# Sync-engine step of the projection phase: ordering the weight-unit load after the transposed-activation stores

A Trainium2 kernel in raw Bass, reviewed for correctness before it was run.

## The reference

~~~python
import math
import jax, jax.numpy as jnp
from jax import lax
import numpy as np
D_MODEL = 1024
BATCH = 1
SEQ = 4096
DEPTH = 1
A_HEADS = 8
A_KV_HEADS = 2
A_HEAD_DIM = 64
A_WIDTH = A_HEADS * A_HEAD_DIM
A_KV_WIDTH = A_KV_HEADS * A_HEAD_DIM
WINDOW = 128
BLOCK = 128
ROPE_THETA = 500000.0
ROPE_DIM = A_HEAD_DIM // 4
B_HEADS = 4
B_KEY_DIM = 64
B_VAL_DIM = 128
B_KEY_WIDTH = B_HEADS * B_KEY_DIM
B_WIDTH = B_HEADS * B_VAL_DIM
B_GATE_RANK = 16
B_GATE_TEMP = 16.0
B_CHUNK = 64
NORM_EPS = 1e-6
NEG_BIG = -1e30
IN_SPLITS = (A_WIDTH, A_KV_WIDTH, A_KV_WIDTH, A_WIDTH,
             B_KEY_WIDTH, B_KEY_WIDTH, B_WIDTH, B_WIDTH, B_GATE_RANK,
             D_MODEL, D_MODEL)
D_IN = 2 * A_WIDTH + 2 * A_KV_WIDTH + 2 * B_KEY_WIDTH + 2 * B_WIDTH + B_GATE_RANK + 2 * D_MODEL
kernel_name = "hybrid_swa_sink_gla_gated_merge"
def rms_norm(x, g):
    xf = x.astype(jnp.float32)
    y = xf * lax.rsqrt(jnp.mean(xf * xf, axis=-1, keepdims=True) + NORM_EPS)
    return (y * g.astype(jnp.float32)).astype(x.dtype)
def partial_rope(t, positions):
    half = ROPE_DIM // 2
    inv_freq = jnp.exp(-math.log(ROPE_THETA) * jnp.arange(half, dtype=jnp.float32) * (2.0 / ROPE_DIM))
    ang = positions.astype(jnp.float32)[..., None] * inv_freq
    cos = jnp.cos(ang)[:, :, None, :]
    sin = jnp.sin(ang)[:, :, None, :]
    tr = t[..., :ROPE_DIM].astype(jnp.float32)
    t1, t2 = tr[..., :half], tr[..., half:]
    rot = jnp.concatenate([t1 * cos - t2 * sin, t2 * cos + t1 * sin], axis=-1)
    return jnp.concatenate([rot.astype(t.dtype), t[..., ROPE_DIM:]], axis=-1)
def sliding_window_gqa_sinks(q, k, v, sinks):
    b, s = q.shape[0], q.shape[1]
    nb = s // BLOCK
    grp = A_HEADS // A_KV_HEADS
    qb = q.reshape(b, nb, BLOCK, A_KV_HEADS, grp, A_HEAD_DIM).astype(jnp.float32)
    kb = k.reshape(b, nb, BLOCK, A_KV_HEADS, A_HEAD_DIM).astype(jnp.float32)
    vb = v.reshape(b, nb, BLOCK, A_KV_HEADS, A_HEAD_DIM).astype(jnp.float32)
    def with_prev(t):
        prev = jnp.pad(t[:, :-1], ((0, 0), (1, 0), (0, 0), (0, 0), (0, 0)))
        return jnp.concatenate([prev, t], axis=2)
    kw, vw = with_prev(kb), with_prev(vb)
    scores = jnp.einsum('bnqhgd,bnkhd->bnhgqk', qb, kw) * (A_HEAD_DIM ** -0.5)
    qi = jnp.arange(BLOCK)[:, None]
    kj = jnp.arange(2 * BLOCK)[None, :] - BLOCK
    band = (kj <= qi) & (qi - kj < WINDOW)
    blk = jnp.arange(nb)[:, None, None]
    valid = band[None] & ((blk > 0) | (kj[None] >= 0))
    scores = jnp.where(valid[None, :, None, None], scores, NEG_BIG)
    sink = sinks.astype(jnp.float32).reshape(A_KV_HEADS, grp)[None, None, :, :, None, None]
    m = jnp.maximum(jnp.max(scores, axis=-1, keepdims=True), sink)
    p = jnp.exp(scores - m)
    denom = jnp.sum(p, axis=-1, keepdims=True) + jnp.exp(sink - m)
    probs = p / denom
    out = jnp.einsum('bnhgqk,bnkhd->bnqhgd', probs, vw)
    return out.reshape(b, s, A_WIDTH).astype(q.dtype)
def gla_chunked(q, k, v, log_a):
    b, s = q.shape[0], q.shape[1]
    nc = s // B_CHUNK
    def chunks(t):
        return t.astype(jnp.float32).reshape(b, nc, B_CHUNK, B_HEADS, t.shape[-1]).transpose(0, 3, 1, 2, 4)
    qc = chunks(q) * (B_KEY_DIM ** -0.5)
    kc, vc, gc = chunks(k), chunks(v), chunks(log_a)
    cum = jnp.cumsum(gc, axis=3)
    last = cum[:, :, :, -1:, :]
    mid = cum[:, :, :, B_CHUNK // 2 - 1:B_CHUNK // 2, :]
    attn = jnp.einsum('bhnid,bhnjd->bhnij', qc * jnp.exp(cum - mid), kc * jnp.exp(mid - cum))
    causal = jnp.tril(jnp.ones((B_CHUNK, B_CHUNK), dtype=bool))
    attn = jnp.where(causal, attn, 0.0)
    o_intra = jnp.einsum('bhnij,bhnjv->bhniv', attn, vc)
    inc = jnp.einsum('bhnjd,bhnjv->nbhdv', kc * jnp.exp(last - cum), vc)
    decay = jnp.exp(last[:, :, :, 0, :]).transpose(2, 0, 1, 3)
    def step(state, xs):
        dec, add = xs
        return dec[..., None] * state + add, state
    init = jnp.zeros((b, B_HEADS, B_KEY_DIM, B_VAL_DIM), jnp.float32)
    _, s_prev = lax.scan(step, init, (decay, inc))
    o_inter = jnp.einsum('bhnid,nbhdv->bhniv', qc * jnp.exp(cum), s_prev)
    o = (o_intra + o_inter).transpose(0, 2, 3, 1, 4)
    return o.reshape(b, s, B_HEADS, B_VAL_DIM)
def hybrid_layer(x, positions, g_in, w_in, w_alpha_up, b_alpha, attn_sinks, g_gla_norm,
                 w_out_a, w_out_b, w_o):
    b, s = x.shape[0], x.shape[1]
    h = rms_norm(x, g_in)
    proj = jnp.einsum('bsd,de->bse', h, w_in)
    split_points = np.cumsum(IN_SPLITS)[:-1].tolist()
    qa, ka, va, za, qb, kb, vb, zb, a_lr, gate_a, gate_b = jnp.split(proj, split_points, axis=-1)
    qa = partial_rope(qa.reshape(b, s, A_HEADS, A_HEAD_DIM), positions)
    ka = partial_rope(ka.reshape(b, s, A_KV_HEADS, A_HEAD_DIM), positions)
    va = va.reshape(b, s, A_KV_HEADS, A_HEAD_DIM)
    oa = sliding_window_gqa_sinks(qa, ka, va, attn_sinks) * jax.nn.silu(za)
    ya = jnp.einsum('bse,ed->bsd', oa, w_out_a)
    log_a = jax.nn.log_sigmoid(
        (jnp.einsum('bsr,re->bse', a_lr, w_alpha_up) + b_alpha).astype(jnp.float32)) / B_GATE_TEMP
    ob = gla_chunked(qb.reshape(b, s, B_HEADS, B_KEY_DIM),
                     kb.reshape(b, s, B_HEADS, B_KEY_DIM),
                     vb.reshape(b, s, B_HEADS, B_VAL_DIM),
                     log_a.reshape(b, s, B_HEADS, B_KEY_DIM))
    ob = ob * lax.rsqrt(jnp.mean(ob * ob, axis=-1, keepdims=True) + NORM_EPS)
    ob = (ob.reshape(b, s, B_WIDTH) * g_gla_norm.astype(jnp.float32)).astype(x.dtype) * jax.nn.silu(zb)
    yb = jnp.einsum('bse,ed->bsd', ob, w_out_b)
    merged = jax.nn.sigmoid(gate_a) * ya + jax.nn.sigmoid(gate_b) * yb
    return x + jnp.einsum('bsd,de->bse', merged, w_o)
def setup_inputs(seed: int = 0) -> dict:
    key = jax.random.key(seed)
    ks = jax.random.split(key, 12)
    nrm = jax.random.normal
    f32 = jnp.float32
    x = nrm(ks[0], (BATCH, SEQ, D_MODEL), f32)
    positions = jnp.broadcast_to(jnp.arange(SEQ, dtype=jnp.int32)[None, :], (BATCH, SEQ))
    g_in = 1.0 + 0.02 * nrm(ks[1], (DEPTH, D_MODEL), f32)
    w_in = nrm(ks[2], (DEPTH, D_MODEL, D_IN), f32) * D_MODEL ** -0.5
    w_alpha_up = nrm(ks[3], (DEPTH, B_GATE_RANK, B_KEY_WIDTH), f32) * B_GATE_RANK ** -0.5
    b_alpha = 0.1 * nrm(ks[4], (DEPTH, B_KEY_WIDTH), f32)
    attn_sinks = 0.5 * nrm(ks[5], (DEPTH, A_HEADS), f32)
    g_gla_norm = 1.0 + 0.02 * nrm(ks[6], (DEPTH, B_WIDTH), f32)
    w_out_a = nrm(ks[7], (DEPTH, A_WIDTH, D_MODEL), f32) * A_WIDTH ** -0.5
    w_out_b = nrm(ks[8], (DEPTH, B_WIDTH, D_MODEL), f32) * B_WIDTH ** -0.5
    w_o = nrm(ks[9], (DEPTH, D_MODEL, D_MODEL), f32) * D_MODEL ** -0.5
    g_final = 1.0 + 0.02 * nrm(ks[10], (D_MODEL,), f32)
    return {"x": x, "positions": positions, "g_in": g_in, "w_in": w_in,
            "w_alpha_up": w_alpha_up, "b_alpha": b_alpha, "attn_sinks": attn_sinks,
            "g_gla_norm": g_gla_norm, "w_out_a": w_out_a, "w_out_b": w_out_b,
            "w_o": w_o, "g_final": g_final}
def reference(x, positions, g_in, w_in, w_alpha_up, b_alpha, attn_sinks, g_gla_norm,
              w_out_a, w_out_b, w_o, g_final):
    h = x
    for layer in range(DEPTH):
        h = hybrid_layer(h, positions, g_in[layer], w_in[layer], w_alpha_up[layer], b_alpha[layer],
                         attn_sinks[layer], g_gla_norm[layer], w_out_a[layer], w_out_b[layer],
                         w_o[layer])
    return rms_norm(h, g_final)
_drawn_inputs = setup_inputs
def setup_inputs(seed=0):
    import zlib
    import numpy as np
    out = dict(_drawn_inputs(seed))
    spreads = {}
    factors = {'g_in': 4.035,
     'b_alpha': 4.176,
     'attn_sinks': 64.0,
     'g_gla_norm': 24.641,
     'g_final': 8.508}
    for name, (base, spread) in spreads.items():
        noise = np.random.default_rng([zlib.crc32(name.encode()), seed]).standard_normal(out[name].shape)
        drawn = base * np.exp(spread * noise) if base else spread * noise
        out[name] = __import__('jax').numpy.asarray(drawn.astype(out[name].dtype))
    for name, factor in factors.items():
        out[name] = (out[name] * factor).astype(out[name].dtype)
    return out
~~~

## The kernel before

This version passed the check below.

Parts that the change does not touch are left out, as marked.

~~~python
from contextlib import ExitStack
import numpy as np
import concourse.bass as bass
from concourse import mybir
ALU = mybir.AluOpType
ACT = mybir.ActivationFunctionType
AX = mybir.AxisListType
F32 = mybir.dt.float32
F16 = mybir.dt.float16
I32 = mybir.dt.int32
U32 = mybir.dt.uint32
RADD = bass.bass_isa.ReduceOp.add
P = 128
D = 1024
KT = D // P
SEQ = 4096
NBLK = SEQ // P
HEADS, KVH, HD = 8, 2, 64
GRP = HEADS // KVH
HALF = HD // 8
THETA = 500000.0
BH, BK, BV = 4, 64, 128
RANK = 16
CH = 64
EPS = 1e-6
NEG = -3e38
PSCALE = 2.0 ** 14
BIG_ARG = 40.0
MAGIC = 12582912.0
ROPE_OPS = 18
QC, KC, VC, ZAC = 0, 512, 640, 768
QBC, KBC, VBC, ZBC, ALC = 1280, 1536, 1792, 2304, 2816
NA = ALC + RANK
NCONST = 5
CHUNKS = [(c, min(c + 512, NA)) for c in range(0, NA, 512)]
NCH = len(CHUNKS)
GATE_U, OUT_U, WO_U, NU = 0, 2 * KT, 2 * KT + 8, 3 * KT + 8
GA, GB, OA, OB, WO = range(5)
MAT_UNITS = {GA: (0, KT), GB: (KT, KT), OA: (OUT_U, 4), OB: (OUT_U + 4, 4), WO: (WO_U, KT)}
PIECES = ([(m, j, q) for j in range(2) for m, n in ((GA, 2), (GB, 2), (OA, 1), (OB, 1)) for q in range(n)]
          + [(WO, j, q) for j in range(2) for q in range(2)])
PK = 4
# ... lines 43 to 55 left out
def hybrid_block(nc, x, positions, g_in, w_branch, w_units, w_alpha_up, b_alpha, attn_sinks, g_gla_norm,
                 g_final, out):
    with ExitStack() as ctx:
        def sb(name, shape, dt=F32, stack=ctx):
            return stack.enter_context(nc.sbuf_tensor(name, shape, dt))
        def sem(name):
            return ctx.enter_context(nc.semaphore(name))
        bank = [ctx.enter_context(nc.psum_tensor(f"bank{i}", [P, 512], F32)) for i in range(8)]
        hts = nc.dram_tensor("hts", [NBLK, P, 2 * KT * P], F16, kind="Internal").ap()
        ots = nc.dram_tensor("ots", [NBLK, P, 2 * D], F16, kind="Internal").ap()
# ... lines 66 to 88 left out
        GH, WA, OPER = 2 * KT * 2 * D, 2 * BH * D, 2 * KT * P
# ... lines 90 to 185 left out
        ACT_K, DVE_K = (0, 1), (2, 3)
        NP_ = len(PIECES)
        NPRE = 5
# ... lines 189 to 207 left out
        with ExitStack() as actx:
# ... lines 209 to 290 left out
            turns = [proj[1][:, 256 * i:256 * (i + 1)] for i in range(1, 4)]
            pos_i = proj[1][:, 1024:1024 + NBLK].bitcast(I32)
            pos_f = proj[1][:, 1056:1056 + NBLK]
            wsq = sa("wsq", [P, NCH, KT])
            wsum = sa("wsum", [P, NCH])
            wall = sa("wall", [P, NCH])
            wpow = sa("wpow", [P, NCH])
            winv = sa("winv", [P, NCH])
            wgi = sa("wgi", [P, NCH, KT])
            s_raw = [[sem(f"raw_{e}_{half}") for half in ("first", "last")] for e in ("even", "odd")]
            s_wsq = sem("w_squares")
            s_wsum = sem("w_square_sum")
            s_wall = sem("w_sum_over_rows")
            s_wsm = sem("w_scales")
            s_whi = [sem("w_hi_by_scalar"), sem("w_hi_by_vector")]
            s_wps = sem("w_scaled_by_pool")
            s_wlo = [sem("w_lo_by_vector"), sem("w_lo_by_pool")]
            s_ub = sem("unit_loaded")
            s_x = [sem("x_even"), sem("x_odd")]
            s_xss = sem("x_square_sum")
            s_xv = sem("x_var")
            s_xt = sem("x_rsqrt_table")
            s_xn = sem("x_rsqrt_newton")
            s_x16 = sem("x_split")
            s_hT = sem("x_transposed")
            s_hst = [sem("hT_stored_even"), sem("hT_stored_odd")]
            s_evA = sem("evac_by_scalar")
            s_evD = sem("evac_by_vector")
            s_vh = sem("v_hi")
            s_vb = sem("v_lo")
            s_rm = sem("rope_products")
            s_rp = sem("roped")
            s_t1 = sem("qk_transposed")
            s_qk = sem("qk_scales")
            s_qT = sem("q_hi")
            s_kh = sem("k_hi")
            s_ql = sem("q_lo")
            s_kT = sem("aT_copied_k_lo")
            s_gT = sem("gT_copied")
            s_z = sem("forget_logits")
            s_zs = sem("forget_logits_copied")
            s_spm = sem("softplus_clamped")
            s_spt = sem("softplus_table")
            s_sp = sem("softplus")
            s_cum = sem("gate_sums")
            s_car = sem("gate_carry")
            s_dif = sem("gate_differences")
            s_e = sem("gate_exps")
            s_gq = sem("gla_factors")
            s_sc = sem("scores")
            s_pv0 = sem("previous_scores_copied")
            s_sel = sem("scores_selected")
            s_mx = sem("row_maxima")
            s_sm = sem("softmax_shift")
            s_es = sem("sink_exps")
            s_ex = sem("score_exps")
            s_den = sem("denominators")
            s_pt = sem("probs_transposed")
            s_pth = sem("probs_hi")
            s_ptl = sem("probs_lo")
            s_ptm = sem("probs_masked")
            s_at = sem("gla_scores")
            s_am = sem("gla_scores_masked")
            s_pvo = sem("attention_out")
            s_kt = sem("gla_keys_turned")
            s_k2 = sem("gla_keys_copied")
            s_go = sem("gla_out")
            s_inc = sem("state_increment")
            s_st = sem("state_updated")
            s_og = sem("gla_out_copied")
            s_gss = sem("gla_square_sum")
            s_gv = sem("gla_var")
            s_gt = sem("gla_rsqrt_table")
            s_gn = sem("gla_rsqrt_newton")
            s_slm = sem("silu_clamped")
            s_slt = sem("silu_tables")
            s_sll = sem("silu_softplus")
            s_sle = sem("silu_sigmoid")
            s_sl = sem("silu")
            s_br = sem("branches_normed")
            s_gat = sem("branches_gated")
            s_om = sem("out_maxima")
            s_o16 = sem("out_split")
            s_ost = sem("out_stored")
            s_rope = sem("rotary_angles")
            s_trig = sem("rotary_tables")
            s_zero = sem("cleared")
            stage = [arena[:, i, :] for i in range(2)]
            def raw(n):
                a, b = CHUNKS[n]
                return stage[n % 2][:, 0:KT * (b - a)].rearrange("p (k n) -> p k n", k=KT)
            def load_chunk(sp, n):
                a, b = CHUNKS[n]
                for s in s_wlo:
                    need(sp, s, n - 1)
                for half in range(2):
                    k = slice(half * KT // 2, (half + 1) * KT // 2)
                    sp.dma_start(raw(n)[:, k], w_branch[half * D // 2:(half + 1) * D // 2, a:b]
                                 .rearrange("(k p) n -> p k n", p=P)).then_inc(s_raw[n % 2][half], 16)
            def chunk_squares(act, n):
                a, b = CHUNKS[n]
                for k in range(KT):
                    if k % (KT // 2) == 0:
                        act.wait_ge(s_raw[n % 2][2 * k // KT], 16 * (n // 2 + 1))
                    last = act.activation(wh[:, k, a:b], raw(n)[:, k, :], ACT.Square, scale=gain[:, k:k + 1],
                                          accum_out=wsq[:, n, k:k + 1])
                last.then_inc(s_wsq, 1)
            def chunk_sum(dve, n):
                dve.wait_ge(s_wsq, n + 1)
                dve.tensor_reduce(wsum[:, n:n + 1], wsq[:, n, :], AX.X, ALU.add).then_inc(s_wsum, 1)
            def chunk_over_rows(pool, n):
                pool.wait_ge(s_wsum, n + 1)
                pool.partition_all_reduce(wall[:, n:n + 1], wsum[:, n:n + 1], P, RADD).then_inc(s_wall, 1)
            def chunk_scale(dve, n):
                c = slice(n, n + 1)
                dve.wait_ge(s_wall, n + 1)
                power_of_two(dve, wall[:, c], wpow[:, c], wscale[:, c], winv[:, c], s_wsm, 5 * n)
                dve.wait_ge(s_wsm, 5 * n + 4)
                dve.tensor_scalar(wgi[:, n, :], gain[:, 0:KT], winv[:, c], None, ALU.mult).then_inc(s_wsm, 1)
            ACT_HI = range(0, 3)
            DVE_HI = range(3, KT)
            DVE_LO = range(0, 7)
            POOL_LO = range(7, KT)
            def chunk_hi(eng, n, ks):
                a, b = CHUNKS[n]
                eng.wait_ge(s_wsm, 5 * n + 5)
                for k in ks:
                    if ks is ACT_HI:
                        last = eng.activation(wh[:, k, a:b], raw(n)[:, k, :], ACT.Copy, scale=wgi[:, n, k:k + 1])
                    else:
                        last = eng.tensor_scalar(wh[:, k, a:b], raw(n)[:, k, :], wgi[:, n, k:k + 1], None,
                                                 ALU.mult)
                last.then_inc(s_whi[0 if ks is ACT_HI else 1], 1)
            def chunk_lo(dve, n):
                a, b = CHUNKS[n]
                dve.wait_ge(s_whi[0], n + 1)
                dve.wait_ge(s_whi[1], n + 1)
                for k in DVE_LO:
                    last = dve.scalar_tensor_tensor(wl[:, k, a:b], raw(n)[:, k, :], wgi[:, n, k:k + 1],
                                                    wh[:, k, a:b], ALU.mult, ALU.subtract)
                last.then_inc(s_wlo[0], 1)
            def chunk_lo_pool(pool, n):
                a, b = CHUNKS[n]
                pool.wait_ge(s_whi[1], n + 1)
                for k in POOL_LO:
                    last = pool.tensor_scalar(raw(n)[:, k, :], raw(n)[:, k, :], wgi[:, n, k:k + 1], None,
                                              ALU.mult)
                last.then_inc(s_wps, 1)
                pool.wait_ge(s_wps, n + 1)
                k = slice(POOL_LO[0], KT)
                pool.tensor_tensor(wl[:, k, a:b], raw(n)[:, k, :], wh[:, k, a:b],
                                   ALU.subtract).then_inc(s_wlo[1], 1)
            def steps(eng, step):
                for t in range(4):
                    step(t, t // 2, t % 2)
                with eng.Fori(0, (NBLK - 6) // 2) as i:
                    for u in range(2):
                        step(i * 2 + (4 + u), i + 2, u)
                for t in range(NBLK - 2, NBLK + 2):
                    step(t, t // 2, t % 2)
            def known(t):
                return isinstance(t, int)
            def has_front(t):
                return not known(t) or t < NBLK
            def has_xprep(t):
                return not known(t) or t + 1 < NBLK
            def has_back(t):
                return not known(t) or 1 <= t <= NBLK
            def has_turn(t):
                return not known(t) or 2 <= t <= NBLK + 1
            block = actx.enter_context(nc.Block())
            @block.sync
            def _(sp):
                def turn_x(n, h, u):
                    sp.dma_start(hT[u].rearrange("p a k t -> p (a k) t"), x16.rearrange("p a n -> p (a n)"),
                                 transpose=True).then_inc(s_hT, 16)
                def load_x(n, h, u):
                    sp.dma_start(xin[u][:, :], x[bass.ds(n * P, P), :]).then_inc(s_x[u], 16)
                load_x(0, 0, 0)
                sp.dma_start(gain[:, 0:KT], g_in).then_inc(s_gin, 16)
                load_chunk(sp, 0)
                sp.dma_start(pos_i, positions).then_inc(s_pos, 16)
                load_chunk(sp, 1)
                sp.dma_start(gain[:, KT:2 * KT], g_in).then_inc(s_const, 16)
                sp.dma_start(gain[:, OUT_U + 4:WO_U], g_gla_norm).then_inc(s_const, 16)
                sp.dma_start(wal[:, :], w_alpha_up).then_inc(s_const, 16)
                sp.dma_start(bal[:, :], b_alpha).then_inc(s_const, 16)
                sp.dma_start(sinks[:, :], attn_sinks.partition_broadcast(P)).then_inc(s_const, 16)
                load_x(1, 0, 1)
                sp.wait_ge(s_x16, 2)
                turn_x(0, 0, 0)
                load_chunk(sp, 2)
                sp.wait_ge(s_hT, 16)
                sp.dma_start(hts[0], hT[0][:, :, :, :].rearrange("p a k t -> p (a k t)")).then_inc(s_hst[0], 16)
                for n in range(3, NCH):
                    load_chunk(sp, n)
                def step(t, h, u):
                    if has_front(t):
                        if known(t):
                            need(sp, s_usq, t)
                        sp.dma_start(unit[:, :], w_units[bass.ds(t, 1)].rearrange("a p n -> (a p) n")
                                     ).then_inc(s_ub, 16)
                    if has_turn(t):
                        need(sp, s_o16, (t - 1) * 4)
                        sp.dma_start(ots[bass.ds(t - 2, 1)].rearrange("a p n -> (a p) n"),
                                     o16[:, :, :].rearrange("p a n -> p (a n)")).then_inc(s_ost, 16)
                    if has_xprep(t):
                        need(sp, s_x16, (t + 2) * 2)
                        if not known(t) or t + 2 < NBLK:
                            load_x(t + 2, h + 1, u)
                        turn_x(t + 1, h + u, 1 - u)
                        need(sp, s_hT, (t + 2) * 16)
                        sp.dma_start(hts[bass.ds(t + 1, 1)].rearrange("a p n -> (a p) n"),
                                     hT[1 - u][:, :, :, :].rearrange("p a k t -> p (a k t)")
                                     ).then_inc(s_hst[1 - u], 16)
                    if known(t) and t == NBLK:
                        sp.wait_ge(s_x16, NBLK * 2)
                        load_piece(sp, 0)
                        sp.wait_ge(s_hT, 16 * NBLK)
                        sp.wait_ge(s_pj, (NBLK - 1) * NCH)
                        sp.wait_ge(s_hst[0], 16 * (NBLK // 2))
                        load_piece(sp, 1)
                        sp.wait_ge(s_usq, NU)
                        sp.wait_ge(s_pj, NBLK * NCH)
                        sp.wait_ge(s_hst[1], 16 * (NBLK // 2))
                        load_piece(sp, 2)
                        sp.wait_ge(s_ost, 16)
                        sp.dma_start(hb0.rearrange("p a k t -> p (a k t)"), hts[0]).then_inc(s_hb[0], 16)
                        sp.dma_start(ob0.rearrange("p a k t -> p (a k) t"), ots[0], transpose=True
                                     ).then_inc(s_ob[0], 16)
                        load_piece(sp, 3)
                        load_piece(sp, 4)
                steps(sp, step)
                for i in range(5, NPRE + 3):
                    load_piece(sp, i)
                for s, n in ((s_hst[0], NBLK // 2), (s_hst[1], NBLK // 2), (s_ost, NBLK)):
                    sp.wait_ge(s, 16 * n)
            @block.gpsimd
            def _(pool):
                pool.memset(ident[:, :], 0.0).then_inc(s_id, 1)
                pool.memset(ident16[:, :], 0.0).then_inc(s_id, 1)
                pool.memset(tri[:, :], 1.0).then_inc(s_id, 1)
                pool.memset(triT[:, :], 1.0).then_inc(s_id, 1)
                pool.memset(triT16[:, :], 1.0).then_inc(s_id, 1)
                pool.memset(triN16[:, :], 1.0).then_inc(s_id, 1)
                pool.wait_ge(s_id, 6)
                for m in (ident, ident16):
                    pool.affine_select(out=m[:, :], in_=m[:, :], compare_op=ALU.not_equal, fill=1.0, base=0,
                                       pattern=[[-1, P]], channel_multiplier=1).then_inc(s_msk, 1)
                for m, op, sign in ((tri, ALU.is_ge, 1), (triT, ALU.is_ge, -1), (triT16, ALU.is_ge, -1),
                                    (triN16, ALU.is_gt, 1)):
                    pool.affine_select(out=m[:, :], in_=m[:, :], compare_op=op, fill=0.0, base=0,
                                       pattern=[[-sign, P]], channel_multiplier=sign).then_inc(s_msk, 1)
                pool.memset(gain[:, OUT_U:OUT_U + 4], 1.0).then_inc(s_gain, 1)
                pool.memset(gain[:, WO_U:NU], 1.0).then_inc(s_gain, 1)
                pool.memset(q1[:, :, :, :], 0.0).then_inc(s_zero, 1)
                pool.memset(q5[:, :, :, :], 0.0).then_inc(s_zero, 1)
                pool.memset(state[:, :, :, :], 0.0).then_inc(s_zero, 1)
                pool.memset(att[:, :, :], 0.0).then_inc(s_zero, 1)
                pool.memset(carry[:, :, :], 0.0).then_inc(s_zero, 1)
                pool.memset(seg[:, :, :], 1.0).then_inc(s_zero, 1)
                pool.wait_ge(s_zero, 6)
                pool.memset(seg[:, :, 0:1], 0.0).then_inc(s_zero, 1)
                for n in range(NCH):
                    chunk_over_rows(pool, n)
                    chunk_lo_pool(pool, n)
                def step(t, h, u):
                    if not has_back(t):
                        return
                    b, pr = t - 1, proj[1 - u]
                    pool.wait_ge(s_evA, t * 3)
                    pool.wait_ge(s_evD, t * 3)
                    pool.wait_ge(s_trig, 2)
                    qk = pr[:, 0:VC].rearrange("p (h d) -> p h d", d=HD)
                    x1, x2 = qk[:, :, 0:HALF], qk[:, :, HALF:2 * HALF]
                    c = cosT[:, bass.ds(b, 1), :].broadcast_to([P, HEADS + KVH, HALF])
                    s = sinT[:, bass.ds(b, 1), :].broadcast_to([P, HEADS + KVH, HALF])
                    for n, (a, f) in enumerate(((x1, c), (x2, s), (x2, c), (x1, s))):
                        pool.tensor_tensor(rt[:, n], a, f, ALU.mult).then_inc(s_rm, 1)
                    need(pool, s_rm, t * 4)
                    pool.tensor_tensor(x1, rt[:, 0], rt[:, 1], ALU.subtract).then_inc(s_rp, 1)
                    pool.tensor_tensor(x2, rt[:, 2], rt[:, 3], ALU.add).then_inc(s_rp, 1)
                    if known(t) and t == NBLK:
                        pool.wait_ge(s_us, 3)
                        pool.partition_all_reduce(uall[:, :], usum[:, :], P, RADD).then_inc(s_ua, 1)
                        for i in range(2):
                            split_piece_pool(pool, i)
                    need(pool, s_sle, t)
                    pool.tensor_tensor(sil[:, 0:512], sil[:, 0:512], pr[:, ZAC:ZAC + 512], ALU.mult).then_inc(s_sl, 1)
                    pool.tensor_tensor(sil[:, 512:], sil[:, 512:], pr[:, ZBC:ZBC + 512], ALU.mult).then_inc(s_sl, 1)
                    if known(t) and t == NBLK:
                        for i in range(2, NPRE):
                            split_piece_pool(pool, i)
                steps(pool, step)
            @block.scalar
            def _(act):
                def x_squares(n, h, u):
                    need(act, s_x[u], 16 * h + 16)
                    act.activation(junk[:, :], xin[u][:, :], ACT.Square, accum_out=ss[:, :]).then_inc(s_xss, 1)
                def x_table(n):
                    rsqrt_table(act, s_xv, n + 1, s_xt, n * 2, var[:, :], lnv[:, :], y0[:, :])
                def evac(t, u, c):
                    a, b = CHUNKS[c]
                    act.wait_ge(s_pj, t * NCH + (c + 1))
                    if c == 0:
                        need(act, s_inc, t - 1)
                        need(act, s_gat, t - 1)
                        src = bank[0][:, :].rearrange("p (g j d) -> p g j d", g=KVH, j=GRP)
                        dst = proj[u][:, 0:512].rearrange("p (j g d) -> p g j d", g=KVH, j=GRP)
                        for g in range(KVH):
                            last = act.activation(dst[:, g], src[:, g], ACT.Copy, scale=wscale[:, 0:1])
                    else:
                        last = act.activation(proj[u][:, a:b], bank[0][:, 0:b - a], ACT.Copy,
                                              scale=wscale[:, c:c + 1])
                    last.then_inc(s_evA, 1)
                act.preload_act_table_set("natural_log_exp_and_others")
                x_squares(0, 0, 0)
                x_table(0)
                act.wait_ge(s_gin, 16)
                for n in range(NCH):
                    chunk_squares(act, n)
                    if n in (2, 4):
                        evac(0, 0, n - 2)
                    chunk_hi(act, n, ACT_HI)
                act.wait_ge(s_rope, 2 + 2 * ROPE_OPS + 3)
                act.activation(sinT[:, :, :].rearrange("p n i -> p (n i)"), ang, ACT.Sin).then_inc(s_trig, 1)
                act.activation(cosT[:, :, :].rearrange("p n i -> p (n i)"), turns[0],
                               ACT.Sin).then_inc(s_trig, 1)
                act.preload_act_table_set("natural_log_exp_and_others")
                def step(t, h, u):
                    b, pr = t - 1, proj[1 - u]
                    back = has_back(t)
                    if has_xprep(t):
                        x_squares(t + 1, h + u, 1 - u)
                    if has_front(t) and not (known(t) and t == 0):
                        evac(t, u, 0)
                    if back:
                        if known(t) and b == 0:
                            act.wait_ge(s_qk, 4)
                        need(act, s_t1, b * 3 + 1)
                        for g in range(KVH):
                            rows = slice(g * HD, (g + 1) * HD)
                            act.activation(qs[rows, g].rearrange("p j t -> p (j t)"), bank[4][rows, :],
                                           ACT.Copy, scale=qkin[rows, 0:1]).then_inc(s_qT, 1)
                        need(act, s_t1, b * 3 + 2)
                        for g in range(KVH):
                            rows = slice(g * HD, (g + 1) * HD)
                            for half in range(2):
                                last = act.activation(ks[1 - u][half * HD:(half + 1) * HD, g], bank[5][rows, 0:P],
                                                      ACT.Copy, scale=qkin[rows, 1:2])
                        last.then_inc(s_kh, 1)
                        need(act, s_t1, b * 3 + 3)
                        act.activation(gT[:, :, :].rearrange("p j t -> p (j t)"), bank[6][:, :],
                                       ACT.Copy).then_inc(s_gT, 1)
                        need(act, s_pvo, b)
                        act.activation(vbuf[1 - u][:, 0], pr[:, VC:VC + P], ACT.Copy, scale=qkin[:, 1:2]
                                       ).then_inc(s_vh, 1)
                    if has_xprep(t):
                        x_table(t + 1)
                    if has_front(t):
                        if known(t) and t == 0:
                            act.wait_ge(s_gain, 2)
                            act.wait_ge(s_const, 16 * NCONST)
                        need(act, s_ub, (t + 1) * 16)
                        act.activation(unit[:, :], unit[:, :], ACT.Square, scale=gain[:, bass.ds(t, 1)],
                                       accum_out=usq[:, bass.ds(t, 1)]).then_inc(s_usq, 1)
                    if back:
                        need(act, s_slm, b * 2 + 2)
                        act.activation(sil, sil, ACT.Exp).then_inc(s_slt, 1)
                        need(act, s_slt, b * 2 + 1)
                        act.activation(sil, sil, ACT.Ln, bias=1.0).then_inc(s_slt, 1)
                        if known(t) and t == NBLK:
                            split_piece(act, 0, ACT_K, ())
                        if not (known(t) and b == 0):
                            for g in range(KVH):
                                need(act, s_sc, b * 4 + (2, 4)[g])
                                act.activation(scs[:, g * GRP:(g + 1) * GRP, :].rearrange("p h k -> p (h k)"),
                                               bank[(5, 7)[g]][:, :], ACT.Copy).then_inc(s_pv0, 1)
                        need(act, s_spm, b + 1)
                        act.activation(sp_, sp_, ACT.Exp).then_inc(s_spt, 1)
                        need(act, s_spt, b * 2 + 1)
                        act.activation(sp_, sp_, ACT.Ln, bias=1.0).then_inc(s_spt, 1)
                        need(act, s_sm, b * 3 + 3)
                        act.activation(es[:, :], dsk[:, :], ACT.Exp).then_inc(s_es, 1)
                        for hd in range(HEADS):
                            act.activation(scs[:, hd, :], scs[:, hd, :], ACT.Exp, bias=nm[:, hd:hd + 1],
                                           scale=ssc[:, 0:1], accum_out=rsum[:, hd:hd + 1]).then_inc(s_ex, 1)
                    if has_front(t) and not (known(t) and t == 0):
                        evac(t, u, 2)
                    if back:
                        for g in range(KVH):
                            need(act, s_pt, b * 2 + 1 + g)
                            act.activation(ptc[:, 0, g * GRP:(g + 1) * GRP].rearrange("p h k -> p (h k)"),
                                           bank[(4, 6)[g]][:, :], ACT.Copy, scale=PSCALE).then_inc(s_pth, 1)
                        need(act, s_dif, b * 4 + 4)
                        need(act, s_gq, b * 8)
                        need(act, s_st, b * 4)
                        for o, i, sc in ((e1, d1, 1), (e2, d1, -1), (e3, d3, 1), (e4, d4, -1),
                                         (e5k, d5, -1)):
                            act.activation(o, i, ACT.Exp, scale=sc / 16.0).then_inc(s_e, 1)
                        act.activation(e5q.rearrange("p (a c) -> p a c", a=2), cum[:, :, 1, :], ACT.Exp,
# ... lines 692 to 1485 left out
_INS = ["x", "positions", "g_in", "w_branch", "w_units", "w_alpha_up", "b_alpha", "attn_sinks",
        "g_gla_norm", "g_final"]
def kernel(**inputs):
# ... lines 1489 to 1501 left out
    for name in _INS:
        a = _np.ascontiguousarray(laid[name])
        arrays[f"in_{name}_dram"] = a
        args.append(nc.dram_tensor(f"in_{name}_dram", a.shape, _mybir.dt.from_np(a.dtype),
                                   kind="ExternalInput").ap())
    out = nc.dram_tensor("out_0_dram", (SEQ, D), _mybir.dt.float32, kind="ExternalOutput").ap()
# ... lines 1508 to 1511 left out
~~~

## The change

Each step of the sync queue loads a weight unit, stores finished outputs, turns the next normalised block into one half of `hT`, and spills that half to `hts`. The change makes the queue wait, at the head of each front step, until the earlier spill from the `hT` half about to be refilled has landed. The semaphore is chosen by the parity of the block, and the target is computed from the pair index and parity. It therefore serves both the unrolled steps and the hardware loop.

~~~diff
--- before.py
+++ after.py
@@ -487,8 +487,9 @@
                 def step(t, h, u):
                     if has_front(t):
                         if known(t):
                             need(sp, s_usq, t)
+                        need(sp, s_hst[1 - u], 16 * (h + u))
                         sp.dma_start(unit[:, :], w_units[bass.ds(t, 1)].rearrange("a p n -> (a p) n")
                                      ).then_inc(s_ub, 16)
                     if has_turn(t):
                         need(sp, s_o16, (t - 1) * 4)
~~~

## The check

The check is the build for the chip, then a run in the instruction-level simulator with its race detector on. The run must end, and the outputs must be finite and agree with the reference within bounds. The ways it can end:

A. it passes
B. a data race: two accesses to the same memory (SBUF, PSUM or DRAM) that nothing orders, a PSUM bank conflict among them
C. a semaphore race: a wait that different increments can meet, or an increment or clear that is not ordered with a wait and can change what the wait sees
D. deadlock or hang: instructions wait on each other for ever, whether the build finds the cycle, the simulator stops, or the run times out
E. NaN or inf turns up in an output or on the way
F. wrong values: finite, but they differ from the reference by more than the check allows
G. a read of memory that was never written or still holds another tile's data, or an access out of bounds
H. the build refuses the kernel: no space, an operand or instruction that the hardware rules do not allow, or a check of the builder such as low-precision accumulation
I. the chip stops the program with an error

## The review, before the run

The change adds one wait on the sync queue and moves no data. A bare wait can fail through a wrong count, a cycle, an ambiguous semaphore or an operand the build refuses.

**Count against increments.** The spill of block k adds 16 to `s_hst[k % 2]`. Block 0 is spilled before `steps` (`.then_inc(s_hst[0], 16)`). Step t spills block t+1 with `.then_inc(s_hst[1 - u], 16)`. On entry to step t, the spills already issued on `s_hst[1 - u]` are blocks up to t-1 of that parity.
- Even t=2h: blocks 1, 3, …, 2h-1 are h stores. The wait is 16*(h+0).
- Odd t=2h+1: blocks 0, 2, …, 2h are h+1 stores. The wait is 16*(h+1).

Both match exactly.

**Edges.**
- t=0 asks for 0. `need` is already called with 0 and -1 in `load_chunk`, so a trivial target is handled.
- t=1 asks `s_hst[0]` for 16, which is block 0 from the preamble.
- t=2 asks `s_hst[1]` for 16, stored in step 0. t=3 asks `s_hst[0]` for 32, from blocks 0 and 2.
- First loop trip, i=0: t=4 asks 32 of `s_hst[1]` (blocks 1, 3). t=5 asks 48 of `s_hst[0]` (blocks 0, 2, 4).
- Last trip, i=12: t=28 asks 224 (14 odd blocks through 27). t=29 asks 240 (15 even blocks through 28).
- t=30 asks 240 (15 odd blocks through 29). t=31 asks 256 (16 even blocks through 30, the last stored in step 29).
- t=32 and 33 have no front, so no wait. The closing waits of `16 * (NBLK // 2)` still match 16 stores per parity.

**Deadlock.** Every increment waited for belongs to a DMA this queue issued at least two steps earlier, or in the preamble. Before issuing it, the queue had passed `need(sp, s_hT, (t + 2) * 16)`, or `sp.wait_ge(s_hT, 16)` for block 0. Such a DMA needs nothing from another engine, so the new edge points only backwards and closes no cycle. Delaying the unit load delays `s_ub` and the scalar Square, but the pending store depends on neither.

**Semaphore ambiguity.** The Trainium skill's "DMA: Bandwidth & Descriptors" warns that a partial count can be filled by a second DMA in flight on the same semaphore. Here the target equals everything issued so far, and the next increment of that semaphore is issued by the same queue later in the step. Only the full set can meet the wait, and later increments follow it.

**Data races.** The unit load moves later and no existing wait is removed. Readers of `unit` still wait on `s_ub`, and the known-step guard `need(sp, s_usq, t)` stays. Inside the loop, protection of `unit` against the previous Square rests on lines not shown, but it passed before and an extra wait only adds order. The same holds for refilling `hT[1 - u]` by `turn_x` after its old spill. That page says two DMAs on one queue are not ordered for completion, and the new wait gives that pair an explicit edge.

**Builder operand.** In the loop, h is `i + 2`, so the target is `16 * (h + u)` over a loop value. `x_squares(t + 1, h + u, 1 - u)` already forms `16 * h + 16` from the same expression, and sync already waits on `(t + 2) * 16`. The semaphore index `1 - u` is a Python integer. The cost is one more register-held target per unrolled half. Scalar has many more such waits in its loop, so running out is unlikely.

**Numerics and memory.** No shape, dtype, bank, tile or arithmetic changes. No uninitialised read or non-finite value can arise from it.

The place deserving least trust is the register-valued wait inside `Fori`, because `need` itself is not shown. Its other uses close most of that doubt.

Chances: A 94%, B 1%, C 1%, D 2%, E 0%, F 0%, G 0%, H 2%, I 0%.

Forecast: A

## The result

The version passed the check.

## An earlier try

An earlier version of this change failed with a data race:

~~~text
RaceCondition: Single-core race (core 0)
WRITE(tiles) without proper synchronization with prior op WRITE(tiles) which is Activation instruction #78, but this WRITE is only synchronized with Activation instructions through #77. The current op is SDMA packets on HWDGE queue of SP (qSPDynamicHW) engines 0,1,2,3,4,5,6,7,8,9,10,11,12,13,14,15 (#27 on engine 0).
Prior Instruction I-600 : ACT Activation wait:S[unit_loaded]>=16 out=[dt.float32@tiles_set+5120:[[6144, 128], [1, 1024]], dt.float32@usq_set:[[32, 128], [1, 1]]] in=[dt.float32@tiles_set+5120:[[6144, 128], [1, 1024]], 0, dt.float32@gain_set:[[32, 128], [1, 1]], 0] func=ActivationFunctionType.Square  update:S[unit_squares]++1
Current Instruction I-92 :  SP DMACopy wait:S[hT_stored_even]>=16 out=[dt.float32@tiles_set+5120:[[6144, 128], [1, 1024]]] in=[dt.float32@in_w_units_dram_set+131072:[[1024, 128], [1, 1024]]] queue=qSPDynamicHW mode=Copy oob_is_err=True cce_op=AluOpType.bypass single_packet=False ant_dge_precooked=True  update:S[unit_loaded]+=16
~~~

From that version to this one:

~~~diff
--- before.py
+++ after.py
@@ -480,18 +480,20 @@
                 sp.wait_ge(s_x16, 2)
                 turn_x(0, 0, 0)
                 load_chunk(sp, 2)
                 sp.wait_ge(s_hT, 16)
                 sp.dma_start(hts[0], hT[0][:, :, :, :].rearrange("p a k t -> p (a k t)")).then_inc(s_hst[0], 16)
                 for n in range(3, NCH):
                     load_chunk(sp, n)
                 def step(t, h, u):
                     if has_front(t):
+                        if known(t):
+                            need(sp, s_usq, t)
                         need(sp, s_hst[1 - u], 16 * (h + u))
                         sp.dma_start(unit[:, :], w_units[bass.ds(t, 1)].rearrange("a p n -> (a p) n")
                                      ).then_inc(s_ub, 16)
                     if has_turn(t):
                         need(sp, s_o16, (t - 1) * 4)
                         sp.dma_start(ots[bass.ds(t - 2, 1)].rearrange("a p n -> (a p) n"),
                                      o16[:, :, :].rearrange("p a n -> p (a n)")).then_inc(s_ost, 16)
                     if has_xprep(t):
                         need(sp, s_x16, (t + 2) * 2)
~~~

## Why

The change adds one wait and keeps every earlier one. It holds if the count is exact, if the wait points only backwards, and if the protection of `unit` stays in place.

**Count.** At step t the wait is `need(sp, s_hst[1 - u], 16 * (h + u))`. For even t=2h, the stores already issued on that parity are blocks 1 to 2h-1, which is h stores. For odd t=2h+1 they are blocks 0 to 2h, which is h+1 stores. The targets are 16*h and 16*(h+1), so each equals everything issued. The earlier try's message prints `wait:S[hT_stored_even]>=16` on the unit load. Its source offset 131072 is 128 rows of 1024, so it is t=1, where the formula gives 16*(0+1).

**No cycle, no ambiguity.** The store of block t+1 is issued later in step t, on the same queue, behind the wait. Only earlier stores can meet the target. Two slips, not run:
- `16 * (h + u + 1)` would hang at t=0. It would ask `s_hst[1]` for 16, which only the spill further down that same step supplies.
- `s_hst[u]` would ask `s_hst[0]` for 16 at t=2, with blocks 0 and 2 both issued on it. The target of 16 would then no longer equal everything issued on that semaphore.

**The unit buffer.** This is the decisive place. Activation writes `unit` in place (`act.activation(unit[:, :], unit[:, :], ACT.Square`), and the next step's DMA overwrites it. In known steps, `need(sp, s_usq, t)` orders the two. There is one increment per Square, so t increments cover Squares 0 to t-1.

The earlier try had the store wait but lacked that guard, and it raced at t=1. The prior op, I-600, waits `S[unit_loaded]>=16`, so it is the Square of t=0. The DMA was ordered only through Activation instruction #77, and the Square is #78.

The code agrees with this. In step 0 the sync queue waits for `s_x16` to reach 4, the split of block 1. On Activation, `x_table(t + 1)` for that block stands just before the Square. Neither that chain nor a store of `hts` says anything about the Square. Restoring the two guard lines is the only difference between that version and this one, and this one passed.

**Inside the loop** the guard is skipped. The passing run raised no race there, so by the race detector's account something orders the load. Steps with a back half have more waits between engines, but the lines that would name the edge are left out.

**Not settled.**
- Whether the new wait is needed. The version before it passed without it, so the reuse of `hT[1 - u]` was already ordered or accepted.
- Whether the guard is needed at any known step other than t=1. The race stopped the earlier try there.
- Which edge protects `unit` in the loop.

The register-valued target `16 * (h + u)` with `h = i + 2` built and ran, so the builder accepts it.

## On a chip

The simulator pass does not show what the extra stall on the sync queue costs, and no chip run is shown. The wait itself rests on a target that is the full 16 for every store issued so far on its semaphore. The Trainium skill's page "DMA: Bandwidth & Descriptors" gives the full 16 as the point where a DMA's data has landed, and warns that a multiple of 16 can be met early when a later DMA on the same semaphore is in flight. The order of `unit` in the hardware loop rests on the simulator's race detector and on lines left out.

## The review in hindsight

The forecast was right. The step that decided it was the parity count: "Both match exactly", followed by the observation that each awaited store was issued at least two steps earlier, or in the preamble, on the same queue. The earlier try's printed wait at t=1 agrees with the count.

The review also noted that "the known-step guard `need(sp, s_usq, t)` stays". It treated this in one line and did not work out that the guard alone covers the Square of t=0 at t=1. The shown Activation step has `x_table` directly before the Square, so the `s_x16` chain stops one instruction short. The review instead gave least trust to the register-valued wait, which caused no trouble. The guard on `unit` was the fragile place.

One reason was also left incomplete. The review used the rule that DMAs on one queue are not ordered for completion to justify the new edge between a store from `hT` and its refill. Within one queue of one engine the page separates finished reading from finished writing, and this pair is a read followed by a write; across the 16 engines the page says that nothing orders DMAs, so the rule as the review stated it is not wrong. The run does not show that the edge was missing before.

## What to carry to other kernels

When a wait is added beside or in place of another on a DMA queue, list for each buffer the DMA writes the last instruction on each engine or queue that touched it, and find the wait that covers each of those instructions. A semaphore signalled by a neighbouring chain can stop one instruction short, as #77 did before #78. Check the first trips separately, because a step with half its work switched off lacks the cross-engine waits that the steady state may supply. For the count, it is enough to set the target equal to all increments issued so far on that semaphore and check that the next one is issued behind the wait.
